# A change to a kernel

A Trainium2 kernel in raw Bass. Each change is traced through the code before it is run; then its result is given, and at the end why.

## The inputs

From the reference program:

~~~python
D_MODEL = 1024
BATCH = 1
SEQ = 256
DEPTH = 2
N_MIXERS = 4
D_FF = 2816
NORM_EPS = 1e-6
ROPE_THETA = 500000.0
ROPE_FRACTION = 4
BLOCK = 128
NEG_INF = -1e30
SWA_HEADS = 16
SWA_KV_HEADS = 2
SWA_HEAD_DIM = 64
SWA_WINDOW = 128
GDN_HEADS = 8
GDN_HEAD_DIM = 128
GDN_CONV = 4
GDN_CHUNK = 64
SSD_D_INNER = 2 * D_MODEL
SSD_HEAD_DIM = 64
SSD_HEADS = SSD_D_INNER // SSD_HEAD_DIM
SSD_GROUPS = 4
SSD_STATE = 128
SSD_CONV = 4
SSD_CHUNK = 128
DIL_PATTERN = ((128, 1), (512, 4), (2048, 16))
DIL_HEADS = 16
DIL_KV_HEADS = 4
DIL_HEAD_DIM = 64
kernel_name = "hybrid_interleaved_swa_gdn_ssd_dilated"
~~~

The reference program's inputs, by name, type and shape:

~~~text
x: float32 [1, 256, 1024]
positions: int32 [1, 256]
l0_norms: float32 [6, 1024]
l0_ffn_w_in: float32 [2, 1024, 5632]
l0_ffn_w_out: float32 [2, 2816, 1024]
a_w_in: float32 [1024, 1280]
a_b_in: float32 [1280]
a_sinks: float32 [16]
a_w_out: float32 [1024, 1024]
l1_norms: float32 [6, 1024]
l1_ffn_w_in: float32 [2, 1024, 5632]
l1_ffn_w_out: float32 [2, 2816, 1024]
b_w_in: float32 [1024, 4112]
b_conv_w: float32 [4, 3072]
b_A_log: float32 [8]
b_dt_bias: float32 [8]
b_norm: float32 [128]
b_w_out: float32 [1024, 1024]
l2_norms: float32 [6, 1024]
l2_ffn_w_in: float32 [2, 1024, 5632]
l2_ffn_w_out: float32 [2, 2816, 1024]
c_w_in: float32 [1024, 5152]
c_conv_w: float32 [4, 3072]
c_conv_b: float32 [3072]
c_dt_bias: float32 [32]
c_A_log: float32 [32]
c_D: float32 [32]
c_norm: float32 [2048]
c_w_out: float32 [2048, 1024]
l3_norms: float32 [6, 1024]
l3_ffn_w_in: float32 [2, 1024, 5632]
l3_ffn_w_out: float32 [2, 2816, 1024]
d_w_in: float32 [1024, 4608]
d_w_out: float32 [1024, 1024]
~~~

## The kernel

This version passes the check below. Parts that the changes do not touch are left out, as marked.

~~~python
from contextlib import ExitStack
import numpy as np
import concourse.bass as bass
from concourse import mybir
F32 = mybir.dt.float32
F32R = mybir.dt.float32r
I32 = mybir.dt.int32
ALU = mybir.AluOpType
ACT = mybir.ActivationFunctionType
AX = mybir.AxisListType
P = 128
D = 1024
KT = D // P
TT = 2
S = TT * P
DFF = 2816
EPS = 1e-6
FC = 256
STEPS = DFF // FC
SLOTS = 3
UNIT = 2048
NH, KVH, DH = 16, 2, 64
GQ = NH // KVH
QC, QKVC = NH * DH, (NH + 2 * KVH) * DH
ROT = DH // 4
HALF = ROT // 2
NEG = -1e30
GH, GD = 8, 128
HG = 4
NG = GH // HG
TAPS = 4
CT = 3 * GH
LEVELS = 7
STAGES = ["ffn", "swa", "ffn", "ffn", "gdn", "ffn"]
UNITS = {"ffn": 3 * STEPS, "swa": 9, "gdn": 21}
INPUTS = {"ffn": 1, "swa": 2, "gdn": 2}
UBASE = [sum(UNITS[s] for s in STAGES[:n]) for n in range(len(STAGES) + 1)]
TBASE = [sum(INPUTS[s] for s in STAGES[:n]) for n in range(len(STAGES) + 1)]
OUT_INPUTS = [TBASE[n] + 1 for n, s in enumerate(STAGES) if s != "ffn"]
FFN_OF = {n: i for i, n in enumerate(n for n, s in enumerate(STAGES) if s == "ffn")}
COEF = [0.5, 1.0, 0.5, 0.5, 1.0, 0.5]
CHUNKS = {1: (1024, "k"), 2: (1536, "k"), 3: (0, "q"), 4: (512, "q"), 5: (2048, "v"), 6: (2560, "v"),
          7: (3072, "z"), 8: (3584, "z")}
PROJ_UNITS = 17
TWO_PI = 2 * np.pi
PI_BELOW = 3.1415925
def build(nc, x, positions, l0_norms, l0_ffn_w_in, l0_ffn_w_out, a_w_in, a_b_in, a_sinks, a_w_out,
# ... lines 48 to 51 left out
    with ExitStack() as ctx:
        def sb(name, shape, dt=F32):
            return ctx.enter_context(nc.sbuf_tensor(name, shape, dt))
        def sem(name):
            return ctx.enter_context(nc.semaphore(name))
# ... lines 57 to 64 left out
        xg = sb("x_gained", [P, TT, D])
# ... lines 66 to 68 left out
        ident = sb("ident", [P, P])
# ... lines 70 to 91 left out
        small = sb("gdn_small", [P, 20, TT, GH])
        PS = ctx.enter_context(nc.psum_tensor("banks", [P, 8, 512], F32))
        def view(at, *shape):
            n = int(np.prod(shape))
            v = arena[:, at:at + n]
            if len(shape) == 2:
                v = v.rearrange("p (a b) -> p a b", a=shape[0])
            if len(shape) == 3:
                v = v.rearrange("p (a b c) -> p a b c", a=shape[0], b=shape[1])
            return v
# ... lines 102 to 109 left out
        pr = view(6400, 3, 384)
# ... lines 111 to 117 left out
        vb = view(2048, TT, D)
        khat = view(4096, TT, D)
# ... lines 120 to 124 left out
        zs = view(12288, TT, D)
# ... lines 126 to 128 left out
        NM = view(15360, 2, 512)
        rT = view(16384, 4, S)
        R1 = view(16384, 2, 512)
        vn1v = [view(8192 + 512 * hg, 512) for hg in range(NG)]
        a1v = [view(9216 + 512 * hg, 512) for hg in range(NG)]
        kbTv = view(10240, TT, D)
        ov = [khat[:, 0, :], vb[:, 0, :]]
        lasth, lastl = xh[:, KT - 2:KT, :], xl[:, KT - 2:KT, :]
        baT = cacc[0:2 * GH, 0, :]
        gpair = {kind: view(11264, D) for kind in ("ffn", "swa")}
        gpair["gdn"] = vb[:, 1, :]
# ... lines 140 to 145 left out
        w_hi, w_lo, w_used = sem("w_hi"), sem("w_lo"), sem("w_used")
        ident_built, tables = sem("ident_built"), sem("tables_built")
        xg_ready, xT_ps, xT_hi, xT_lo = sem("xg_ready"), sem("xT_psum"), sem("xT_hi"), sem("xT_lo")
# ... lines 149 to 156 left out
        sp_ready, qkv_ready, rope_ready = sem("swa_proj"), sem("qkv_ready"), sem("rope_ready")
        sT_ps, sT_done = sem("qkT_psum"), sem("qkT_done")
# ... lines 159 to 172 left out
        qss_done, rq_done, v_done, z_done, zn_done, kd_done = (
            sem("q_sumsq"), sem("q_scale"), sem("v_beta"), sem("z_silu"), sem("z_normed"), sem("k_decayed"))
# ... lines 175 to 177 left out
        y_ps, y_cp, wt_ps, wt_done = sem("y_psum"), sem("y_copied"), sem("wt_psum"), sem("wt_updated")
        c3 = {k: sem("c3_" + k) for k in ("vn0p", "vn0", "o0p", "o0", "s1p", "s1", "zp", "r1", "ap", "a1",
                                         "vn1p", "vn1", "bp", "o1")}
        osq, oss_done, ro_done = sem("o_squared"), sem("o_sumsq"), sem("o_scale")
        def own(eng, s):
            n = [0]
            def link(ins, wait=True):
                n[0] += 1
                ins.then_inc(s, 1)
                if wait:
                    eng.wait_ge(s, n[0])
                return n[0]
            return link
        def tile_done(eng, t, first, n, used):
            if t == 0:
                eng.wait_ge(first, n)
            else:
                eng.wait_ge(w_used, used)
        def order(ti, m):
            return (m % 2, m // 2) if ti in OUT_INPUTS else (m // 2, m % 2)
        def bc(ap, n):
            return ap.unsqueeze(2).to_broadcast([P, ap.shape[1], n])
        def rows(ap, n):
            return ap.unsqueeze(1).to_broadcast([P, n, ap.shape[1]])
        def heads(ap, n=HG):
            return ap.rearrange("p (h d) -> p h d", h=n)
# ... lines 204 to 206 left out
            def slot(u, c, halves):
                if not (isinstance(u, int) and u < SLOTS):
                    sp.wait_ge(w_lo, u - SLOTS + 1)
                for dst, src in halves(raw[:, c % SLOTS, :]):
                    sp.dma_start(dst, src).then_inc(raw_in[c % SLOTS], 16)
            def up(w, j, k0):
                v = w.rearrange("(k p) (s n) -> p k s n", p=P, s=2)
                at = bass.ds(j * FC, FC)
                return lambda r: [(r.rearrange("p (k s n) -> p k s n", k=4, s=2)[:, :, s, :], v[:, k0:k0 + 4, s, at])
                                  for s in range(2)]
            def down(w, r0):
                return lambda r: [(r[:, k * D:(k + 1) * D], w[bass.ds(r0 + k * P, P), :]) for k in range(2)]
            def block(w, k0, nk, c0, nc_):
                v = w.rearrange("(k p) n -> p k n", p=P)
                h = nk // 2
                return lambda r: [(r[:, q * h * nc_:(q + 1) * h * nc_].rearrange("p (k n) -> p k n", k=h),
                                   v[:, k0 + q * h:k0 + (q + 1) * h, c0:c0 + nc_]) for q in range(2)]
            def ffn(base, wi, wo):
                slot(base, 0, up(wi, 0, 0))
                slot(base + 1, 1, up(wi, 0, 4))
                with sp.Fori(1, STEPS) as j:
                    slot(base + j * 3 - 1, 2, up(wi, j, 0))
                    slot(base + j * 3, 0, up(wi, j, 4))
                    slot(base + j * 3 + 1, 1, down(wo, j * FC - FC))
                slot(base + 3 * STEPS - 1, 2, down(wo, (STEPS - 1) * FC))
# ... lines 232 to 254 left out
        def _(pool):
            link = own(pool, pool_own)
            def gain_load(g):
                src = (l0_norms if g < 6 else l1_norms)[g % 6]
                pool.dma_start(gain[:, g % 2, :], src.partition_broadcast(P)).then_inc(gain_in[g % 2], 16)
            def select(v, op, fill, base, pattern, mult):
                link(pool.affine_select(out=v, in_=v, compare_op=op, fill=fill, base=base, pattern=pattern,
                                        channel_multiplier=mult))
            gain_load(0)
            gain_load(1)
            pool.memset(mhalf[:], -0.5)
            pool.memset(ones[:], 1.0)
            link(pool.memset(ident[:], 0.0))
# ... lines 268 to 286 left out
            for i in range(HALF):
                last = pool.memset(es[:, 0, i:i + 1], float(freq[i]))
            last.then_inc(tables, 1)
            def power(out, src, scale, shift, n, final=None):
                v = pwv[:, 0:n]
                link(pool.tensor_scalar(v, src, scale, shift, ALU.mult, ALU.add))
                ins = pool.tensor_tensor(out if final is None else v, v, mhalf[:, 0:n], ALU.pow)
                if final is not None:
                    link(ins)
                    ins = pool.tensor_scalar(out, v, final, None, ALU.mult)
                return ins
            def rope_group(t, c0, nh):
                v = qkv[:, t, c0:c0 + nh * DH].rearrange("p (h d) -> p h d", h=nh)
                x1, x2 = v[:, :, 0:HALF], v[:, :, HALF:ROT]
                tm = [rope[:, i, 0:nh * HALF].rearrange("p (h d) -> p h d", h=nh) for i in range(4)]
                c, s = rows(cs[:, t, :], nh), rows(sn[:, t, :], nh)
                pool.tensor_tensor(tm[0], x1, c, ALU.mult)
                pool.tensor_tensor(tm[1], x2, s, ALU.mult)
                pool.tensor_tensor(tm[2], x2, c, ALU.mult)
                link(pool.tensor_tensor(tm[3], x1, s, ALU.mult))
                pool.tensor_tensor(x1, tm[0], tm[1], ALU.subtract)
                return pool.tensor_tensor(x2, tm[2], tm[3], ALU.add)
# ... lines 309 to 332 left out
            def fl(i):
                return small[:, i, :, :].rearrange("p t h -> p (t h)")
            def gdn():
# ... lines 336 to 352 left out
                def decays():
                    pool.wait_ge(gc_done, 2)
                    pool.tensor_tensor(sm[10], sm[10], sm[9], ALU.subtract).then_inc(gdl, 1)
                    pool.wait_ge(gdl, 1)
                    pool.tensor_scalar(sm[13], sm[9], -1.0, None, ALU.mult).then_inc(gdl, 1)
# ... lines 358 to 384 left out
                for t in range(TT):
                    pool.tensor_tensor(heads(zs[:, t, :], GH), heads(zs[:, t, :], GH), rows(nrm[:], GH),
                                       ALU.mult).then_inc(zn_done, 1)
                pool.wait_ge(kT_ps, 8)
                pool.wait_ge(ekd_done, 1)
                pool.tensor_tensor(heads(khat[:, 1, :], GH), heads(khat[:, 0, :], GH),
                                   bc(small[:, 10, 0, :], GD), ALU.mult).then_inc(kd_done, 1)
                for q in range(4 * LEVELS):
                    level, b = divmod(q, 4)
# ... lines 394 to 400 left out
                        pool.wait_ge(y_ps, q - 5)
                    pool.tensor_tensor(heads(NM[:, q % 2, :]), heads(Nm[:, b, :]), rows(lvl[:, level, :], HG),
                                       ALU.mult).then_inc(nm_ready, 1)
                for t in range(TT):
                    pool.wait_ge(oss_done, t + 1)
                    power(small[:, 19, t, :], small[:, 18, t, :], 1.0 / GD, EPS, GH).then_inc(ro_done, 1)
                    pool.wait_ge(ro_done, t + 1)
            def base_of_next(n, kind):
                if kind == "gdn":
                    pool.wait_ge(c3["r1"], NG)
                pool.wait_ge(gain_in[0], 16 * (n + 2))
                pool.wait_ge(gain_in[1], 16 * (n + 1))
                pool.tensor_tensor(gpair[kind], gain[:, 0, :], gain[:, 1, :], ALU.mult).then_inc(base_ready, 1)
                pool.wait_ge(xT_ps, 4 * TBASE[n + 1])
                for t in range(TT):
                    pool.tensor_tensor(xg[:, t, :], xs[:, t, :], gain[:, 0, :], ALU.mult).then_inc(base_ready, 1)
            for n, kind in enumerate(stages):
                pool.wait_ge(xsq, TT * (n + 1))
                power(rstd[:], xss[:], 1.0 / D, EPS, TT).then_inc(rstd_ready, 1)
                pool.wait_ge(rstd_ready, n + 1)
                if n:
# ... lines 422 to 445 left out
        def _(act):
# ... lines 447 to 456 left out
            def hi(u, c, n=UNIT):
                if isinstance(u, int) and u >= total:
                    return
                third = (u - c % 3) // 3 if isinstance(u, int) else None
                act.wait_ge(raw_in[c % 3], 32 * (third + 1))
                if u >= SLOTS:
                    act.wait_ge(w_used, u - SLOTS + 1)
                act.activation(whi[:, c % 3, 0:n], raw[:, c % 3, 0:n], ACT.Copy).then_inc(w_hi, 1)
            def hi_loop(base, j, c):
                act.wait_ge(raw_in[c % 3], j * 32 + 32 * (base // 3 + c // 3 + 1))
                act.wait_ge(w_used, j * 3 + (base + c - SLOTS + 1))
                act.activation(whi[:, c % 3, :], raw[:, c % 3, :], ACT.Copy).then_inc(w_hi, 1)
            def turned(ti, m):
                t, h = order(ti, m)
                act.wait_ge(xT_ps, 4 * ti + m + 1)
                act.activation(xh[:, 4 * h:4 * h + 4, t * P:(t + 1) * P], heads(PS[:, 6 + h, :]),
                               ACT.Copy).then_inc(xT_hi, 1)
            def square_y(n, t):
                tile_done(act, t, y_ready, n + 1, UBASE[n + 1])
                act.wait_ge(xsq, TT * n + t + 1)
                act.activation(junk[:, t, :].rearrange("p (a b) -> p a b", a=2), PS[:, 2 * t:2 * t + 2, :],
                               ACT.Square, accum_out=yss[:, t:t + 1]).then_inc(ysq, 1)
# ... lines 479 to 506 left out
                def silu(j):
                    for t in range(TT):
                        if t == 0:
                            act.wait_ge(h_ready, j + (STEPS * f + 1))
                        elif isinstance(j, int):
                            act.wait_ge(w_used, base + (3 * j + 1 if j else 2))
                        else:
                            act.wait_ge(w_used, j * 3 + (base + 1))
                        act.activation(sg[:, t, :], PS[:, 4 + t, 0:FC], ACT.Silu,
                                       scale=rstd[:, t:t + 1]).then_inc(silu_done, 1)
                def turn(j, high=hTh[:, :, :]):
                    act.wait_ge(hT_ps, j + (STEPS * f + 1))
                    act.activation(high.rearrange("p k s -> p (k s)"), PS[:, 6, :], ACT.Copy).then_inc(hT_hi, 1)
# ... lines 520 to 540 left out
            def swa(n):
# ... lines 542 to 546 left out
                def turn(e):
                    act.wait_ge(sT_ps, e + 1)
                    if e == 0:
                        act.activation(kT.rearrange("p k s -> p (k s)"), PS[:, 6, :], ACT.Copy).then_inc(sT_done, 1)
                    else:
                        act.activation(qT[:, 2 * e - 2:2 * e, :].rearrange("p k s -> p (k s)"),
                                       PS[:, 6 + e % 2, :], ACT.Copy).then_inc(sT_done, 1)
                def sink_exp(kv):
                    act.wait_ge(snk_in, kv + 1)
                    v = es[:, :, kv * GQ:(kv + 1) * GQ]
                    act.activation(v, v, ACT.Exp).then_inc(es_done, 1)
# ... lines 558 to 560 left out
                for h in range(NH):
                    if h == 4:
                        hi(base + 7, 7)
                    if h == GQ + 1:
                        sink_exp(0)
                    if h == 2:
                        turn(3)
                        turn(4)
                    act.wait_ge(s_masked, 2 * h + 2)
# ... lines 570 to 581 left out
            def gdn(n):
                base = UBASE[n]
                def f(i):
                    return small[:, i, :, :]
# ... lines 586 to 656 left out
                for b in range(4):
                    act.wait_ge(t0_ps, b + 1)
                    act.activation(Tm[:, 4 * b:4 * b + 4, :], heads(PS[:, 6 + b % 2, :]), ACT.Copy).then_inc(t0_done, 1)
                for q in range(4 * (LEVELS - 1)):
                    act.wait_ge(y_ps, q + 1)
                    if q >= 2:
                        act.wait_ge(wt_ps, q - 1)
                    act.activation(Dm[:, q % 2, :], PS[:, q % 2, :], ACT.Copy).then_inc(y_cp, 1)
                for hg in range(NG):
                    act.wait_ge(c3["vn0p"], hg + 1)
                    act.activation(Dm[:, hg, :], PS[:, hg, :], ACT.Copy).then_inc(c3["vn0"], 1)
                for hg in range(NG):
                    act.wait_ge(c3["s1p"], hg + 1)
                    act.activation(NM[:, hg, :], PS[:, 4 + hg, :], ACT.Copy).then_inc(c3["s1"], 1)
                for hg in range(NG):
                    act.wait_ge(c3["vn1p"], hg + 1)
                    act.activation(vn1v[hg], PS[:, 2 + hg, :], ACT.Copy).then_inc(c3["vn1"], 1)
                for t in range(TT):
                    act.wait_ge(c3["o0"] if t == 0 else c3["o1"], NG)
                    act.activation(kbTv[:, t, :], ov[t], ACT.Square).then_inc(osq, 1)
                for m in range(4):
                    turned(TBASE[n] + 1, m)
                for c in range(20, 22):
# ... lines 680 to 686 left out
        def _(pe):
            def mm3(dst, sh, sl, wh, wl, start, stop):
                pe.matmul(dst, sh, wh, start=start, stop=False)
                pe.matmul(dst, sh, wl, start=False, stop=False)
                return pe.matmul(dst, sl, wh, start=False, stop=stop)
            def turn_x(ti, m):
                t, h = order(ti, m)
                pe.wait_ge(xg_ready, 4 * ti + m + 1)
                if t:
                    pe.wait_ge(xT_lo, 4 * ti + (m if ti in OUT_INPUTS else m - 1))
                for k in range(4):
                    last = pe.transpose(PS[:, 6 + h, k * P:(k + 1) * P],
                                        xg[:, t, (4 * h + k) * P:(4 * h + k + 1) * P], ident[:])
                last.then_inc(xT_ps, 1)
            def wide(c, t, bank, ncol, nk, k0, start, stop, ks=None):
                wh = whi[:, c % 3, 0:nk * ncol].rearrange("p (k n) -> p k n", k=nk)
                wl = wlo[:, c % 3, 0:nk * ncol].rearrange("p (k n) -> p k n", k=nk)
                for k in ks or range(nk):
                    tok = slice(t * P, (t + 1) * P)
                    last = mm3(bank, xh[:, k0 + k, tok], xl[:, k0 + k, tok], wh[:, k, :], wl[:, k, :],
                               start and k == 0, stop and k == nk - 1)
                return last
# ... lines 709 to 721 left out
            def begin(n):
                ti = TBASE[n]
                if n == 0:
                    turn_x(ti, 0)
                turn_x(ti, 1)
                pe.wait_ge(w_lo, UBASE[n] + 1)
                pe.wait_ge(xT_lo, 4 * ti + 1)
            def turn_next(n):
                if n + 1 < len(stages):
                    turn_x(TBASE[n + 1], 0)
            def ffn(n):
                f, base, ti = FFN_OF[n], UBASE[n], TBASE[n]
                def up(c, t, k0):
                    return wide(c, t, PS[:, 4 + t, :], 512, 4, k0, k0 == 0, k0 == 4)
                def turn(j):
                    pe.wait_ge(g_done, j * 2 + (2 * STEPS * f + 2))
                    for k in range(2):
                        for t in range(TT):
                            last = pe.transpose(PS[:, 6, k * S + t * P:k * S + (t + 1) * P],
                                                gated[:, t, k * P:(k + 1) * P], ident[:])
                    last.then_inc(hT_ps, 1)
                def up_step(j):
                    pe.wait_ge(w_lo, j * 3 + base)
                    for t in range(TT):
                        pe.wait_ge(g_done, j * 2 + (2 * STEPS * f + t - 1))
                        last = up(2, t, 0)
                    last.then_inc(w_used, 1)
                    turn(j - 1)
                    pe.wait_ge(w_lo, j * 3 + (base + 1))
                    up(0, 0, 4).then_inc(h_ready, 1)
                    up(0, 1, 4).then_inc(w_used, 1)
                def step(j, first):
                    up_step(j)
                    pe.wait_ge(w_lo, j * 3 + (base + 2))
                    pe.wait_ge(hT_lo, j + STEPS * f)
                    for t in range(TT):
                        last = down(1, t, hTh, hTl, first, False)
                    last.then_inc(w_used, 1)
                def first_tile():
                    up(0, 0, 0)
                    pe.wait_ge(w_lo, base + 2)
                    pe.wait_ge(xT_lo, 4 * ti + 2)
                    wide(1, 0, PS[:, 4, :], 512, 4, 4, False, False, (0, 1))
                    turn_x(ti, 2)
                    wide(1, 0, PS[:, 4, :], 512, 4, 4, False, True, (2, 3)).then_inc(h_ready, 1)
                    turn_x(ti, 3)
# ... lines 768 to 784 left out
                pe.wait_ge(hT_lo, STEPS * f + j + 1)
                down(2, 0, lasth, lastl, False, True).then_inc(y_ready, 1)
                down(1, 1, hTh, hTl, False, False).then_inc(w_used, 1)
                down(2, 1, lasth, lastl, False, True, (0,))
                turn_next(n)
                down(2, 1, lasth, lastl, False, True, (1,)).then_inc(w_used, 1)
            def out_proj(n, c0, turned=False):
                base, ti = UBASE[n], TBASE[n] + 1
                def part(i, t, ks=(0, 1)):
                    pe.wait_ge(xT_lo, 4 * ti + 2 * (i // 2) + t + 1)
                    return down(c0 + i, t, xh[:, 2 * i:2 * i + 2, :], xl[:, 2 * i:2 * i + 2, :], i == 0, i == 3,
                                ks)
                if not turned:
                    turn_x(ti, 0)
                    turn_x(ti, 1)
                for i in range(2):
                    pe.wait_ge(w_lo, base + c0 + i + 1)
                    part(i, 0)
                    if i == 0:
                        pe.wait_ge(xg_ready, 4 * ti + 4)
                        turn_x(ti, 2)
                    part(i, 1).then_inc(w_used, 1)
                    if i == 0:
                        turn_x(ti, 3)
                pe.wait_ge(w_lo, base + c0 + 3)
                part(2, 0)
                pe.wait_ge(w_lo, base + c0 + 4)
                part(3, 0).then_inc(y_ready, 1)
                part(2, 1).then_inc(w_used, 1)
                part(3, 1, (0,))
                turn_next(n)
                part(3, 1, (1,)).then_inc(w_used, 1)
            def swa(n):
                base, ti = UBASE[n], TBASE[n]
                vcol = QC + P
                def turn_q(e):
                    for i in range(2):
                        for t in range(TT):
                            pair = 2 * e - 2 + i
                            last = pe.transpose(PS[:, 6 + e % 2, i * S + t * P:i * S + (t + 1) * P],
                                                qkv[:, t, pair * P:(pair + 1) * P], ident[:])
                    last.then_inc(sT_ps, 1)
                def scores(h):
                    pair, po, kv = h // 2, (h % 2) * DH, h // GQ
                    pe.wait_ge(sT_done, 3 if h < GQ else 5)
                    if h >= 2:
                        pe.wait_ge(s_masked, 2 * (h - 1))
                    q, k = qT[po:po + DH, pair, :], kT[po:po + DH, kv, :]
                    pe.matmul(PS[:, h % 2, 0:P], q[:, 0:P], k[:, 0:P], start=True, stop=True)
                    pe.matmul(PS[:, h % 2, P:384], q[:, P:S], k, start=True, stop=True).then_inc(s_ready, 1)
                kvbank = [PS[:, 4 + t, 0:2 * P] for t in range(TT)]
                begin(n)
                wide(0, 0, kvbank[0], 2 * P, KT, 0, True, False, range(4))
                pe.wait_ge(xT_lo, 4 * ti + 2)
                wide(0, 0, kvbank[0], 2 * P, KT, 0, False, True, range(4, KT)).then_inc(sp_ready, 1)
                pe.wait_ge(w_lo, base + 2)
                pe.wait_ge(ys_done, n)
# ... lines 842 to 850 left out
                for c in range(2, 5):
# ... lines 852 to 858 left out
                    if c == 4:
                        pe.wait_ge(sT_done, 3)
                        pe.wait_ge(qkv_ready, 4)
                        scores(0)
                        scores(1)
                    wide(c, 1, PS[:, 2 * chunk + 1, :], 512, 4, 4 * h, h == 0, h == 1).then_inc(w_used, 1)
                    if c == 3:
                        pe.wait_ge(rope_ready, 2)
# ... lines 867 to 872 left out
                        pe.transpose(PS[:, 7, 0:TAPS * CT], cwr[0:TAPS * CT, :],
                                     ident[0:TAPS * CT, 0:TAPS * CT]).then_inc(cw_ps, 1)
                        pe.wait_ge(rope_ready, 4)
                        pe.wait_ge(cw_done, 1)
                        turn_q(1)
                        pe.wait_ge(sT_done, 1)
                        turn_q(2)
                for step in range(2, NH + 3):
                    if step == 2:
                        pe.wait_ge(rope_ready, 6)
                        pe.wait_ge(sT_done, 2)
                        turn_q(3)
                        pe.wait_ge(sT_done, 3)
                        turn_q(4)
                        pe.wait_ge(qkv_ready, 6)
                    if step < NH:
                        scores(step)
                    g = step - 2
                    if 0 <= g < NH:
                        pe.wait_ge(p_ready, g + 1)
                        if g >= 2:
                            pe.wait_ge(pT_done, g - 1)
                        for i in range(3):
                            last = pe.transpose(PS[:, 2 + g % 2, i * P:(i + 1) * P], pr[:, g % 3, i * P:(i + 1) * P],
                                                ident[:])
                        last.then_inc(pT_ps, 1)
                    g = step - 3
                    if g >= 0:
                        pe.wait_ge(pT_done, g + 1)
                        if g == 0:
                            pe.wait_ge(sT_done, 5)
                        kv = g // GQ
                        v = slice(vcol + kv * DH, vcol + (kv + 1) * DH)
# ... lines 906 to 908 left out
                        pe.matmul(PS[:, 6 + kv, at], pT[:, g % 2, 2 * P:384], qkv[:, 1, v],
                                  start=False, stop=True).then_inc(pv_done, 1)
                    if step == NH - 1:
                        pe.wait_ge(xg_ready, 4 * ti + 6)
                        turn_x(ti + 1, 0)
                    if step == NH:
                        turn_x(ti + 1, 1)
                out_proj(n, 5, True)
            def gdn(n):
                base, ti = UBASE[n], TBASE[n]
                g_flat = small[:, 8, :, :].rearrange("p t h -> p (t h)")
                def col(i):
                    return slice(i * P, (i + 1) * P)
                def four(bank, lhs, rhs, start=True):
                    for i in range(HG):
                        last = pe.matmul(PS[:, bank, col(i)], lhs(i), rhs(i), start=start, stop=True)
                    return last
                def turn_chunk(c):
                    pe.wait_ge(ch_evac, 2 * c)
                    if c > 1:
                        pe.wait_ge(conv_done, 4 * (c - 1))
                    for i in range(4):
                        for t in range(TT):
                            at = (i % 2) * S + t * P
                            last = pe.transpose(PS[:, 6 + i // 2, at:at + P], stage[:, t, col(i)], ident[:])
                        if i % 2:
                            last.then_inc(fT_ready, 1)
# ... lines 936 to 1069 left out
                for hg in range(NG):
                    four(hg, lambda i: Wm[:, 8 * hg + i, :], lambda i: vb[:, 0, (hg * HG + i) * P:(hg * HG + i + 1) * P]
                         ).then_inc(c3["vn0p"], 1)
                pe.wait_ge(kd_done, 1)
                for hg in range(NG):
                    pe.wait_ge(c3["vn0"], hg + 1)
                    four(4 + hg, lambda i: khat[:, 1, (hg * HG + i) * P:(hg * HG + i + 1) * P],
                         lambda i: Dm[:, hg, col(i)]).then_inc(c3["s1p"], 1)
                for hg in range(NG):
                    four(2 + hg, lambda i: PTm[:, 2 * hg, col(i)], lambda i: Dm[:, hg, col(i)]).then_inc(c3["o0p"], 1)
                for hg in range(NG):
                    pe.wait_ge(c3["s1"], hg + 1)
                    four(6 + hg, lambda i: kbT[:, hg * HG + i, P:S], lambda i: NM[:, hg, col(i)]).then_inc(c3["zp"], 1)
                for hg in range(NG):
                    four(hg, lambda i: gqT[:, hg * HG + i, P:S], lambda i: NM[:, hg, col(i)]).then_inc(c3["ap"], 1)
                for hg in range(NG):
                    pe.wait_ge(c3["r1"], hg + 1)
                    pe.wait_ge(c3["o0"], hg + 1)
                    four(2 + hg, lambda i: Wm[:, 8 * hg + 4 + i, :], lambda i: R1[:, hg, col(i)]
                         ).then_inc(c3["vn1p"], 1)
                for hg in range(NG):
                    pe.wait_ge(c3["vn1"], hg + 1)
                    four(4 + hg, lambda i: PTm[:, 2 * hg + 1, col(i)], lambda i: vn1v[hg][:, col(i)]
                         ).then_inc(c3["bp"], 1)
                out_proj(n, PROJ_UNITS)
            pe.wait_ge(ident_built, 1)
# ... lines 1096 to 1098 left out
        def _(dve):
            link = own(dve, dve_own)
            def lo(u, c):
                if isinstance(u, int) and u >= total:
                    return
                dve.wait_ge(w_hi, u + 1)
                dve.tensor_tensor(wlo[:, c % 3, :], raw[:, c % 3, :], whi[:, c % 3, :], ALU.subtract).then_inc(w_lo, 1)
            def turned(ti, m):
                t, h = order(ti, m)
                dve.wait_ge(xT_hi, 4 * ti + m + 1)
                at = (slice(None), slice(4 * h, 4 * h + 4), slice(t * P, (t + 1) * P))
                dve.tensor_tensor(xl[at], heads(PS[:, 6 + h, :]), xh[at], ALU.subtract).then_inc(xT_lo, 1)
            def scaled(n, t, g, out, h):
                dve.wait_ge(yrs_ready, TT * n + t + 1)
                return link(dve.scalar_tensor_tensor(out=out, in0=PS[:, 2 * t + h, :], scalar=yrs[:, t:t + 1],
                                                     in1=g[:, h * 512:h * 512 + 512], op0=ALU.mult, op1=ALU.mult),
                            wait=False)
# ... lines 1116 to 1144 left out
            def next_input(n, t):
                dve.wait_ge(base_ready, 3 * (n + 1))
                if t:
                    dve.wait_ge(xg_ready, 4 * TBASE[n + 1] + 2)
                made = [scaled(n, t, gpair[stages[n]], tmp[:, h, :], h) for h in range(2)]
                for h in range(2):
                    cols = slice(h * 512, h * 512 + 512)
                    dve.wait_ge(dve_own, made[h])
                    dve.tensor_tensor(xg[:, t, cols], tmp[:, h, :], xg[:, t, cols], ALU.add).then_inc(xg_ready, 1)
# ... lines 1154 to 1193 left out
                def mul(j):
                    for t in range(TT):
                        dve.wait_ge(silu_done, j * 2 + (2 * STEPS * f + t + 1))
                        dve.scalar_tensor_tensor(out=gated[:, t, :], in0=PS[:, 4 + t, FC:2 * FC],
                                                 scalar=rstd[:, t:t + 1], in1=sg[:, t, :],
                                                 op0=ALU.mult, op1=ALU.mult).then_inc(g_done, 1)
                def turn(j, high=hTh[:, :, :], low=hTl[:, :, :]):
                    dve.wait_ge(hT_hi, j + (STEPS * f + 1))
                    flat = "p k s -> p (k s)"
                    dve.tensor_tensor(low.rearrange(flat), PS[:, 6, :], high.rearrange(flat),
                                      ALU.subtract).then_inc(hT_lo, 1)
# ... lines 1205 to 1221 left out
            def swa(n):
                base = UBASE[n]
                scale = -DH ** -0.5
                def masked(h):
                    dve.wait_ge(s_ready, h + 1)
                    if h >= 2:
                        dve.wait_ge(p_ready, h - 1)
                    for t, cols in enumerate((slice(0, P), slice(P, 384))):
                        dve.tensor_tensor_reduce(out=sc[:, h % 2, cols], in0=PS[:, h % 2, cols],
                                                 in1=smask[:, cols], scale=scale, scalar=nsink[:, h:h + 1],
                                                 op0=ALU.add, op1=ALU.min,
                                                 accum_out=nm[:, t, h:h + 1]).then_inc(s_masked, 1)
                def normed(kv):
                    hs = slice(kv * GQ, (kv + 1) * GQ)
                    dve.wait_ge(den_done, kv + 1)
                    link(dve.reciprocal(es[:, :, hs], rl[:, :, hs]))
                    dve.wait_ge(pv_done, GQ * (kv + 1))
                    for t in range(TT):
                        dve.tensor_tensor(heads(xg[:, t, kv * 512:kv * 512 + 512], GQ),
                                          heads(PS[:, 4 + 2 * t + kv, :], GQ), bc(es[:, t, hs], DH), ALU.mult
                                          ).then_inc(xg_ready, 1)
                def rows_out(g, bank, c0, nc_, used, tiles=range(TT)):
                    for t in tiles:
                        tile_done(dve, t, sp_ready, g + 1, used)
                        dve.scalar_tensor_tensor(out=qkv[:, t, c0:c0 + nc_], in0=PS[:, bank(t), 0:nc_],
                                                 scalar=rstd[:, t:t + 1], in1=bias[:, c0:c0 + nc_],
                                                 op0=ALU.mult, op1=ALU.add).then_inc(qkv_ready, 1)
                dve.wait_ge(rstd_ready, n + 1)
                rows_out(0, lambda t: 4 + t, QC, QKVC - QC, base + 1)
                lo(base + 3, 3)
                lo(base + 4, 4)
                rows_out(1, lambda t: t, 0, 512, base + 3)
                lo(base + 5, 5)
                lo(base + 6, 6)
                dve.wait_ge(cw_ps, 1)
                dve.tensor_copy(cw[:], PS[:, 7, 0:TAPS * CT]).then_inc(cw_done, 1)
                rows_out(2, lambda t: 2 + t, 512, 512, base + 5, (0,))
                masked(0)
                masked(1)
                rows_out(2, lambda t: 2 + t, 512, 512, base + 5, (1,))
# ... lines 1262 to 1280 left out
            def gdn(n):
                base = UBASE[n]
                def f(i):
                    return small[:, i, :, :]
# ... lines 1285 to 1361 left out
                for r in range(nq):
# ... lines 1363 to 1366 left out
                        dve.tensor_tensor(v, v, heads(PS[:, 4 + r % 2, :]), ALU.subtract)
                    v = Wm[:, 4 * b:4 * b + 4, :]
                    dve.tensor_tensor(v, v, heads(PS[:, 2 + r % 2, :]), ALU.subtract).then_inc(wt_done, 1)
                dve.wait_ge(rq_done, 4)
                dve.wait_ge(eg_done, 1)
                for hg in range(NG):
                    hs, cols = slice(hg * HG, hg * HG + HG), slice(hg * 512, hg * 512 + 512)
                    dve.wait_ge(c3["o0p"], hg + 1)
                    dve.tensor_tensor(heads(khat[:, 0, cols]), heads(PS[:, 2 + hg, :]), bc(small[:, 17, 0, hs], GD),
                                      ALU.mult).then_inc(c3["o0"], 1)
                for hg in range(NG):
                    hs, cols = slice(hg * HG, hg * HG + HG), slice(hg * 512, hg * 512 + 512)
                    dve.wait_ge(c3["zp"], hg + 1)
                    link(dve.tensor_tensor(heads(R1[:, hg, :]), heads(PS[:, 6 + hg, :]), bc(small[:, 11, 1, hs], GD),
                                           ALU.mult))
                    dve.tensor_tensor(R1[:, hg, :], vb[:, 1, cols], R1[:, hg, :], ALU.subtract
                                      ).then_inc(c3["r1"], 1)
                for hg in range(NG):
                    hs = slice(hg * HG, hg * HG + HG)
                    dve.wait_ge(c3["ap"], hg + 1)
                    dve.tensor_tensor(heads(a1v[hg]), heads(PS[:, hg, :]), bc(small[:, 11, 1, hs], GD),
                                      ALU.mult).then_inc(c3["a1"], 1)
                for hg in range(NG):
                    hs, cols = slice(hg * HG, hg * HG + HG), slice(hg * 512, hg * 512 + 512)
                    dve.wait_ge(c3["bp"], hg + 1)
                    dve.wait_ge(c3["a1"], hg + 1)
                    link(dve.tensor_tensor(a1v[hg], PS[:, 4 + hg, :], a1v[hg], ALU.add))
                    dve.tensor_tensor(heads(vb[:, 0, cols]), heads(a1v[hg]), bc(small[:, 17, 1, hs], GD),
                                      ALU.mult).then_inc(c3["o1"], 1)
                for t in range(TT):
                    dve.wait_ge(osq, t + 1)
                    dve.tensor_reduce(small[:, 18, t, :], heads(kbTv[:, t, :], GH), AX.X, ALU.add
                                      ).then_inc(oss_done, 1)
                dve.wait_ge(zn_done, TT)
                for hg in range(NG):
                    hs, cols = slice(hg * HG, hg * HG + HG), slice(hg * 512, hg * 512 + 512)
                    for t in range(TT):
                        dve.wait_ge(ro_done, t + 1)
                        link(dve.tensor_tensor(heads(ov[t][:, cols]), heads(ov[t][:, cols]),
                                               bc(small[:, 19, t, hs], GD), ALU.mult))
                        dve.tensor_tensor(xg[:, t, cols], ov[t][:, cols], zs[:, t, cols], ALU.mult
                                          ).then_inc(xg_ready, 1)
                for m in range(4):
                    turned(TBASE[n] + 1, m)
                for c in range(20, 22):
                    lo(base + c, c)
            for n, kind in enumerate(stages):
# ... lines 1414 to 1417 left out
            for t in range(TT):
# ... lines 1419 to 1421 left out
                for h in range(2):
                    cols = slice(h * 512, h * 512 + 512)
                    dve.wait_ge(dve_own, made[h])
                    dve.tensor_tensor(xs[:, t, cols], xs[:, t, cols], tmp[:, h, :], ALU.add).then_inc(x_out, 1)
_INS = ["x", "positions", "l0_norms", "l0_ffn_w_in", "l0_ffn_w_out", "a_w_in", "a_b_in", "a_sinks", "a_w_out",
        "l1_norms", "l1_ffn_w_in", "l1_ffn_w_out", "b_w_in", "b_conv_w", "b_A_log", "b_dt_bias", "b_norm", "b_w_out"]
def kernel(**inputs):
# ... lines 1429 to 1434 left out
    for name in _INS:
        a = _np.ascontiguousarray(inputs[name])
        arrays[f"in_{name}"] = a
        args.append(nc.dram_tensor(f"in_{name}", a.shape, _mybir.dt.from_np(a.dtype), kind="ExternalInput").ap())
    o = nc.dram_tensor("out_0", (1, S, D), F32, kind="ExternalOutput").ap()
# ... lines 1440 to 1443 left out
~~~

## The check

Each version is built for the chip and then run in the instruction-level simulator with its race detector on. The run must end, and the outputs must be finite and agree with the reference within bounds. A version can fail by a data race, a semaphore race, a deadlock, NaN or inf, wrong values, a read of memory that it has not written, or a refusal by the build. The simulator fills memory that was never written with NaN and refuses most reads of bytes that still belong to an earlier tile. The race detector takes semaphore waits and drains, with what follows from them, as order. Queue order serves between TensorE's matmuls and transposes, except in the row-tile case below; on another engine it does not order a compute instruction's write after an earlier compute instruction's read, whatever the distance. It also counts as data races, when nothing orders them, two engines on one PSUM bank and 32-partition quadrant, reads included; two matmuls from different row tiles of one tiling mode into one bank and quadrant; and two Pool instructions in which different Q7 cores both read or both write the same 16 partitions, the cores being counted from each operand's start partition. A wait on an engine's compute instruction covers its earlier compute instructions. Most reads of SBUF or PSUM bytes last written under another tensor's name are refused, padding included.

## Change 1, to the kernel above

~~~diff
--- before.py
+++ after.py
@@ -25,6 +25,7 @@
 ROT = DH // 4
 HALF = ROT // 2
 NEG = -1e30
+QBANK = [6, 4, 7, 5, 6]
 GH, GD = 8, 128
 HG = 4
 NG = GH // HG
@@ -131,8 +132,8 @@
         R1 = view(16384, 2, 512)
         vn1v = [view(8192 + 512 * hg, 512) for hg in range(NG)]
         a1v = [view(9216 + 512 * hg, 512) for hg in range(NG)]
-        kbTv = view(10240, TT, D)
         ov = [khat[:, 0, :], vb[:, 0, :]]
+        osqv = [khat[:, 1, :], view(11264, D)]
         lasth, lastl = xh[:, KT - 2:KT, :], xl[:, KT - 2:KT, :]
         baT = cacc[0:2 * GH, 0, :]
         gpair = {kind: view(11264, D) for kind in ("ffn", "swa")}
@@ -178,6 +179,7 @@
         y_ps, y_cp, wt_ps, wt_done = sem("y_psum"), sem("y_copied"), sem("wt_psum"), sem("wt_updated")
         c3 = {k: sem("c3_" + k) for k in ("vn0p", "vn0", "o0p", "o0", "s1p", "s1", "zp", "r1", "ap", "a1",
                                          "vn1p", "vn1", "bp", "o1")}
+        gated1 = sem("o_gated1")
         osq, oss_done, ro_done = sem("o_squared"), sem("o_sumsq"), sem("o_scale")
         def own(eng, s):
             n = [0]
@@ -261,7 +263,6 @@
                 link(pool.affine_select(out=v, in_=v, compare_op=op, fill=fill, base=base, pattern=pattern,
                                         channel_multiplier=mult))
             gain_load(0)
-            gain_load(1)
             pool.memset(mhalf[:], -0.5)
             pool.memset(ones[:], 1.0)
             link(pool.memset(ident[:], 0.0))
@@ -287,6 +288,7 @@
             for i in range(HALF):
                 last = pool.memset(es[:, 0, i:i + 1], float(freq[i]))
             last.then_inc(tables, 1)
+            gain_load(1)
             def power(out, src, scale, shift, n, final=None):
                 v = pwv[:, 0:n]
                 link(pool.tensor_scalar(v, src, scale, shift, ALU.mult, ALU.add))
@@ -401,10 +403,15 @@
                         pool.wait_ge(y_ps, q - 5)
                     pool.tensor_tensor(heads(NM[:, q % 2, :]), heads(Nm[:, b, :]), rows(lvl[:, level, :], HG),
                                        ALU.mult).then_inc(nm_ready, 1)
-                for t in range(TT):
-                    pool.wait_ge(oss_done, t + 1)
-                    power(small[:, 19, t, :], small[:, 18, t, :], 1.0 / GD, EPS, GH).then_inc(ro_done, 1)
-                    pool.wait_ge(ro_done, t + 1)
+                link(pool.tensor_tensor(sm[14], sm[17], sm[17], ALU.mult))
+                for m in range(2 * NG):
+                    t, hg = divmod(m, NG)
+                    hs = slice(hg * HG, hg * HG + HG)
+                    pool.wait_ge(oss_done, m + 1)
+                    r = small[:, 19, t, hs]
+                    link(pool.tensor_tensor(r, small[:, 18, t, hs], small[:, 14, t, hs], ALU.mult))
+                    link(power(r, r, 1.0 / GD, EPS, HG))
+                    pool.tensor_tensor(r, r, small[:, 17, t, hs], ALU.mult).then_inc(ro_done, 1)
             def base_of_next(n, kind):
                 if kind == "gdn":
                     pool.wait_ge(c3["r1"], NG)
@@ -550,7 +557,7 @@
                         act.activation(kT.rearrange("p k s -> p (k s)"), PS[:, 6, :], ACT.Copy).then_inc(sT_done, 1)
                     else:
                         act.activation(qT[:, 2 * e - 2:2 * e, :].rearrange("p k s -> p (k s)"),
-                                       PS[:, 6 + e % 2, :], ACT.Copy).then_inc(sT_done, 1)
+                                       PS[:, QBANK[e], :], ACT.Copy).then_inc(sT_done, 1)
                 def sink_exp(kv):
                     act.wait_ge(snk_in, kv + 1)
                     v = es[:, :, kv * GQ:(kv + 1) * GQ]
@@ -563,7 +570,7 @@
                         hi(base + 7, 7)
                     if h == GQ + 1:
                         sink_exp(0)
-                    if h == 2:
+                    if h == 3:
                         turn(3)
                         turn(4)
                     act.wait_ge(s_masked, 2 * h + 2)
@@ -669,11 +676,15 @@
                     act.wait_ge(c3["s1p"], hg + 1)
                     act.activation(NM[:, hg, :], PS[:, 4 + hg, :], ACT.Copy).then_inc(c3["s1"], 1)
                 for hg in range(NG):
+                    act.wait_ge(c3["o0p"], hg + 1)
+                    act.activation(osqv[0][:, hg * 512:hg * 512 + 512], PS[:, 2 + hg, :], ACT.Square
+                                   ).then_inc(osq, 1)
+                for hg in range(NG):
                     act.wait_ge(c3["vn1p"], hg + 1)
                     act.activation(vn1v[hg], PS[:, 2 + hg, :], ACT.Copy).then_inc(c3["vn1"], 1)
-                for t in range(TT):
-                    act.wait_ge(c3["o0"] if t == 0 else c3["o1"], NG)
-                    act.activation(kbTv[:, t, :], ov[t], ACT.Square).then_inc(osq, 1)
+                for hg in range(NG):
+                    act.wait_ge(c3["o1"], hg + 1)
+                    act.activation(osqv[1][:, hg * 512:hg * 512 + 512], a1v[hg], ACT.Square).then_inc(osq, 1)
                 for m in range(4):
                     turned(TBASE[n] + 1, m)
                 for c in range(20, 22):
@@ -796,16 +807,16 @@
                                 ks)
                 if not turned:
                     turn_x(ti, 0)
-                    turn_x(ti, 1)
                 for i in range(2):
                     pe.wait_ge(w_lo, base + c0 + i + 1)
                     part(i, 0)
-                    if i == 0:
-                        pe.wait_ge(xg_ready, 4 * ti + 4)
-                        turn_x(ti, 2)
-                    part(i, 1).then_inc(w_used, 1)
-                    if i == 0:
-                        turn_x(ti, 3)
+                if not turned:
+                    turn_x(ti, 1)
+                pe.wait_ge(xg_ready, 4 * ti + 4)
+                turn_x(ti, 2)
+                part(0, 1).then_inc(w_used, 1)
+                turn_x(ti, 3)
+                part(1, 1).then_inc(w_used, 1)
                 pe.wait_ge(w_lo, base + c0 + 3)
                 part(2, 0)
                 pe.wait_ge(w_lo, base + c0 + 4)
@@ -821,12 +832,12 @@
                     for i in range(2):
                         for t in range(TT):
                             pair = 2 * e - 2 + i
-                            last = pe.transpose(PS[:, 6 + e % 2, i * S + t * P:i * S + (t + 1) * P],
+                            last = pe.transpose(PS[:, QBANK[e], i * S + t * P:i * S + (t + 1) * P],
                                                 qkv[:, t, pair * P:(pair + 1) * P], ident[:])
                     last.then_inc(sT_ps, 1)
                 def scores(h):
                     pair, po, kv = h // 2, (h % 2) * DH, h // GQ
-                    pe.wait_ge(sT_done, 3 if h < GQ else 5)
+                    pe.wait_ge(sT_done, (2 if h < 4 else 3) if h < GQ else 5)
                     if h >= 2:
                         pe.wait_ge(s_masked, 2 * (h - 1))
                     q, k = qT[po:po + DH, pair, :], kT[po:po + DH, kv, :]
@@ -873,18 +884,17 @@
                         pe.transpose(PS[:, 7, 0:TAPS * CT], cwr[0:TAPS * CT, :],
                                      ident[0:TAPS * CT, 0:TAPS * CT]).then_inc(cw_ps, 1)
                         pe.wait_ge(rope_ready, 4)
+                        pe.wait_ge(qkv_ready, 2)
+                        turn_q(1)
                         pe.wait_ge(cw_done, 1)
-                        turn_q(1)
-                        pe.wait_ge(sT_done, 1)
                         turn_q(2)
                 for step in range(2, NH + 3):
                     if step == 2:
+                        pe.wait_ge(qkv_ready, 6)
+                    if step == 3:
                         pe.wait_ge(rope_ready, 6)
-                        pe.wait_ge(sT_done, 2)
                         turn_q(3)
-                        pe.wait_ge(sT_done, 3)
                         turn_q(4)
-                        pe.wait_ge(qkv_ready, 6)
                     if step < NH:
                         scores(step)
                     g = step - 2
@@ -1085,6 +1095,7 @@
                 for hg in range(NG):
                     pe.wait_ge(c3["r1"], hg + 1)
                     pe.wait_ge(c3["o0"], hg + 1)
+                    pe.wait_ge(osq, hg + 1)
                     four(2 + hg, lambda i: Wm[:, 8 * hg + 4 + i, :], lambda i: R1[:, hg, col(i)]
                          ).then_inc(c3["vn1p"], 1)
                 for hg in range(NG):
@@ -1252,9 +1263,9 @@
                 lo(base + 4, 4)
                 rows_out(1, lambda t: t, 0, 512, base + 3)
                 lo(base + 5, 5)
-                lo(base + 6, 6)
                 dve.wait_ge(cw_ps, 1)
                 dve.tensor_copy(cw[:], PS[:, 7, 0:TAPS * CT]).then_inc(cw_done, 1)
+                lo(base + 6, 6)
                 rows_out(2, lambda t: 2 + t, 512, 512, base + 5, (0,))
                 masked(0)
                 masked(1)
@@ -1367,47 +1378,57 @@
                         dve.tensor_tensor(v, v, heads(PS[:, 4 + r % 2, :]), ALU.subtract)
                     v = Wm[:, 4 * b:4 * b + 4, :]
                     dve.tensor_tensor(v, v, heads(PS[:, 2 + r % 2, :]), ALU.subtract).then_inc(wt_done, 1)
-                dve.wait_ge(rq_done, 4)
                 dve.wait_ge(eg_done, 1)
-                for hg in range(NG):
-                    hs, cols = slice(hg * HG, hg * HG + HG), slice(hg * 512, hg * 512 + 512)
+                dve.wait_ge(zn_done, TT)
+                def part_of(hg):
+                    return slice(hg * HG, hg * HG + HG), slice(hg * 512, hg * 512 + 512)
+                def sumsq(t, hg):
+                    hs, cols = part_of(hg)
+                    dve.wait_ge(osq, 2 * t + hg + 1)
+                    dve.tensor_reduce(small[:, 18, t, hs], heads(osqv[t][:, cols]), AX.X, ALU.add).then_inc(oss_done, 1)
+                def output(t, hg):
+                    hs, cols = part_of(hg)
+                    dve.wait_ge(ro_done, 2 * t + hg + 1)
+                    dve.tensor_tensor(heads(xg[:, t, cols]), heads(ov[t][:, cols]), bc(small[:, 19, t, hs], GD),
+                                      ALU.mult).then_inc(xg_ready, 1)
+                for hg in range(NG):
+                    hs, cols = part_of(hg)
                     dve.wait_ge(c3["o0p"], hg + 1)
-                    dve.tensor_tensor(heads(khat[:, 0, cols]), heads(PS[:, 2 + hg, :]), bc(small[:, 17, 0, hs], GD),
-                                      ALU.mult).then_inc(c3["o0"], 1)
-                for hg in range(NG):
-                    hs, cols = slice(hg * HG, hg * HG + HG), slice(hg * 512, hg * 512 + 512)
+                    dve.tensor_tensor(khat[:, 0, cols], PS[:, 2 + hg, :], zs[:, 0, cols], ALU.mult
+                                      ).then_inc(c3["o0"], 1)
+                for hg in range(NG):
+                    hs, cols = part_of(hg)
                     dve.wait_ge(c3["zp"], hg + 1)
                     link(dve.tensor_tensor(heads(R1[:, hg, :]), heads(PS[:, 6 + hg, :]), bc(small[:, 11, 1, hs], GD),
                                            ALU.mult))
                     dve.tensor_tensor(R1[:, hg, :], vb[:, 1, cols], R1[:, hg, :], ALU.subtract
                                       ).then_inc(c3["r1"], 1)
                 for hg in range(NG):
-                    hs = slice(hg * HG, hg * HG + HG)
+                    sumsq(0, hg)
+                for hg in range(NG):
+                    hs, cols = part_of(hg)
                     dve.wait_ge(c3["ap"], hg + 1)
                     dve.tensor_tensor(heads(a1v[hg]), heads(PS[:, hg, :]), bc(small[:, 11, 1, hs], GD),
                                       ALU.mult).then_inc(c3["a1"], 1)
-                for hg in range(NG):
-                    hs, cols = slice(hg * HG, hg * HG + HG), slice(hg * 512, hg * 512 + 512)
+                output(0, 0)
+                for hg in range(NG):
                     dve.wait_ge(c3["bp"], hg + 1)
                     dve.wait_ge(c3["a1"], hg + 1)
-                    link(dve.tensor_tensor(a1v[hg], PS[:, 4 + hg, :], a1v[hg], ALU.add))
-                    dve.tensor_tensor(heads(vb[:, 0, cols]), heads(a1v[hg]), bc(small[:, 17, 1, hs], GD),
-                                      ALU.mult).then_inc(c3["o1"], 1)
-                for t in range(TT):
-                    dve.wait_ge(osq, t + 1)
-                    dve.tensor_reduce(small[:, 18, t, :], heads(kbTv[:, t, :], GH), AX.X, ALU.add
-                                      ).then_inc(oss_done, 1)
-                dve.wait_ge(zn_done, TT)
-                for hg in range(NG):
-                    hs, cols = slice(hg * HG, hg * HG + HG), slice(hg * 512, hg * 512 + 512)
-                    for t in range(TT):
-                        dve.wait_ge(ro_done, t + 1)
-                        link(dve.tensor_tensor(heads(ov[t][:, cols]), heads(ov[t][:, cols]),
-                                               bc(small[:, 19, t, hs], GD), ALU.mult))
-                        dve.tensor_tensor(xg[:, t, cols], ov[t][:, cols], zs[:, t, cols], ALU.mult
-                                          ).then_inc(xg_ready, 1)
-                for m in range(4):
-                    turned(TBASE[n] + 1, m)
+                    dve.tensor_tensor(a1v[hg], PS[:, 4 + hg, :], a1v[hg], ALU.add).then_inc(c3["o1"], 1)
+                for hg in range(NG):
+                    hs, cols = part_of(hg)
+                    sumsq(1, hg)
+                    dve.wait_ge(c3["o1"], hg + 1)
+                    dve.tensor_tensor(vb[:, 0, cols], a1v[hg], zs[:, 1, cols], ALU.mult).then_inc(gated1, 1)
+                    if hg == 0:
+                        turned(TBASE[n] + 1, 0)
+                dve.wait_ge(gated1, NG)
+                output(1, 0)
+                output(0, 1)
+                turned(TBASE[n] + 1, 1)
+                output(1, 1)
+                turned(TBASE[n] + 1, 2)
+                turned(TBASE[n] + 1, 3)
                 for c in range(20, 22):
                     lo(base + c, c)
             for n, kind in enumerate(stages):
~~~

### Trace

1. Hunks in order.
- `QBANK = [6, 4, 7, 5, 6]`: q-transpose banks by `e`.
- `kbTv` removed; `osqv = [khat[:, 1, :], view(11264, D)]` added.
- New semaphore `gated1`.
- Pool: `gain_load(1)` moves behind the table memsets.
- Pool gdn tail: `sm[14] = sm[17]²`, four trips on `oss_done`/`ro_done`, slots 14, 17, 18, 19.
- ACT swa `turn` reads `QBANK[e]`; `turn(3)`, `turn(4)` move from h=2 to h=3.
- ACT gdn: new Square of `PS[:, 2 + hg, :]` behind `o0p`; Square of `a1v[hg]` behind `o1`; `osq` counts to 4.
- PE `out_proj`: `part` and `turn_x` reordered.
- PE swa: `turn_q` banks, `scores` threshold, waits in c==3, `turn_q(3)`, `turn_q(4)` at step 3.
- PE gdn: `vn1p` also waits on `osq`.
- DVE swa: `cw` copy moves before `lo(base + 6, 6)`.
- DVE gdn tail rewritten; `dve.wait_ge(rq_done, 4)` removed.

2. Banks 2 and 3 in the gdn tail. PE writes them with `four(2 + hg, ... PTm ...).then_inc(c3["o0p"], 1)`: `o0p`=1 after bank 2, `o0p`=2 after bank 3. Two readers follow:
- DVE: `dve.wait_ge(c3["o0p"], hg + 1)`, then `tensor_tensor(khat[:, 0, cols], PS[:, 2 + hg, :], zs[:, 0, cols])`, incrementing `o0`.
- ACT (new): `act.wait_ge(c3["o0p"], hg + 1)`, then `activation(osqv[0][...], PS[:, 2 + hg, :], ACT.Square)`, incrementing `osq`.

Both read the whole bank, 128 partitions × 512 fp32, so all four quadrants. Does anything order one after the other?

3. What the ACT Square at hg=0 has seen. The printed ACT waits before it are `t0_ps`, `y_ps`, `wt_ps`, `vn0p` 1..2, `s1p` 1..2, `o0p` 1. PE increments `s1p` and `o0p` after waiting on `kd_done` and `vn0`, from Pool and ACT. The first printed PE wait on `o0` is in the `vn1p` loop, four loops later. So no chain from the DVE read of bank 2 reaches the Square. Earlier left-out waits cannot supply one, since that read itself waits on `o0p`.

4. What the DVE read at hg=0 has seen. It follows `eg_done`, `zn_done` ≥ 2 and `o0p` ≥ 1. The first DVE wait on `osq` is `sumsq(0, 0)`, placed after the `o0` and `r1` loops. `zn_done` comes from Pool before `kd_done`, well ahead of `o0p`. Nothing puts the Square before the DVE read either. At hg=1 the same holds for bank 3 with `o0p`=2: ACT's second Square waits only on `o0p`, and DVE's second read too. The added `pe.wait_ge(osq, hg + 1)` protects both readers against the later `vn1p` overwrite, but it does not order the readers against each other. In the passing code ACT read these banks only after `vn1p`, which followed `o0`. The Trainium skill, page "PSUM — Partial Sum Buffer", states that two different engines on one bank and quadrant at once raise a collision error, a ScalarE read against a VectorE read included, and the check counts this as a data race. The two reads are unordered on every schedule.

5. Earlier in time: the swa banks. c==3: `turn_q(1)` writes bank 4, last read by `rows_out(0, 4 + t)`, increments `qkv_ready` 1 and 2; `pe.wait_ge(qkv_ready, 2)` closes it. `turn_q(2)` writes bank 7, read by the `cw` copy; `pe.wait_ge(cw_done, 1)` precedes it. Step 3: `turn_q(3)` writes bank 5, covered by the same `qkv_ready` wait. `turn_q(4)` writes bank 6, read by ACT `turn(0)`; `sT_done` ≥ 3 at c==4 covers it. PV writes at g=0 (step 3) follow `pe.wait_ge(sT_done, 5)`, so banks 4, 5, 6 have been copied out by then. Some PV lines are left out.

6. swa counts. `scores(h)` for h<4 uses pairs 0, 1, written by `turn(1)`, which makes `sT_done`=2; h=4..7 uses `turn(2)` (3); h≥8 needs 5. Can step 3 deadlock? PE step 2: `scores(2)` needs `s_masked` ≥ 2; transposes need `p_ready` ≥ 1. Step 3: `turn_q(3)`, `turn_q(4)`, `scores(3)` needs `s_masked` ≥ 4, `p_ready` ≥ 2, then `pT_done` ≥ 1 and `sT_done` ≥ 5. ACT reaches h=3 after h=2, which needs `s_masked` ≥ 6, from `masked(2)` after `s_ready` 3 of step 2. `sT_ps` 4 and 5 come at the start of step 3. The printed lines form no cycle; the producer of `pT_done` is left out.

7. `out_proj`, with `order` m = 0..3 giving (t,h) = (0,0), (1,0), (0,1), (1,1). `part(0,0)` and `part(1,0)` need `xT_lo` 4ti+1. `turn_x(ti,1)` rewrites bank 6 after `xT_lo` ≥ 4ti+1. `turn_x(ti,2)` writes bank 7; `turn_x(ti,3)` rewrites it after `xT_lo` ≥ 4ti+3. `w_used` still increments once per unit, unit 0 after `part(0,1)`, unit 1 after `part(1,1)`. `part(1,0)` needs `w_lo` base+c0+2 with no `w_used` for c0; three slots allow that.

8. gdn `xg_ready` order: `output(0,0)`, `(1,0)`, `(0,1)`, `(1,1)` give 4ti+1..4ti+4, matching `order`. `turned(…,0)` needs `turn_x(ti,0)`, which needs only `output(0,0)`. `turned(…,1)` needs `xg_ready` 4ti+2, already issued. `output(1,1)` precedes `turned(…,2)`, so PE's wait for 4ti+4 is met. `ro_done` index 2t+hg+1 matches Pool's `divmod(m, NG)`; `output(1,0)` needs 3, from `sumsq(1,0)`. No cycle here.

9. New buffers. `osqv[0]` is `khat[:, 1, :]`, read by the `s1p` matmuls; ACT has waited `s1p` ≥ 2 before writing it. `osqv[1]` is arena 11264..12287, inside the old `kbTv` range 10240..12287, written after `o1`, which follows `bp` and so the `zp` and `ap` matmuls. `gpair["gdn"]` is `vb[:, 1, :]`, so no overlap there. `a1v[hg]` is only read after `o1`, by ACT and DVE, in SBUF. `output(0, hg)` reads `khat[:, 0]`: the chain `o0` → `vn1p` → `bp` covers hg=1; for `output(0,0)` later `link` waits on DVE cover the earlier write.

10. Pool and values. The new code forms r = s·(ss·s²/GD + EPS)^-0.5 with s in slot 17, equal to the old scale followed by the RMS factor; `zs` is applied earlier, which commutes. `power` writes `pwv[:, 0:4]` with links between steps. The dropped `rq_done` wait moves the reads of slot 17 to Pool; the writer of slot 17, the definition of `sm` and other users of slot 14 are left out. `gain_load(1)` keeps its count on `gain_in[1]`.

11. Weighing. The swa, `out_proj` and count changes close on printed waits. Steps 2 to 4 show ACT and DVE reading bank 2, then bank 3, behind the same `o0p` value with no order between them, certain on every schedule and met before the rest of the gdn tail. The version is forecast to fail with a PSUM bank conflict, a data race.

Verdict before the run: it fails with a data race (chance of passing: 4 in 100).

### Result

The version failed with a data race.

~~~text
PsumBankConflict: PSUM bank conflict (core 0): Activation READ(banks) and the earlier DVE READ(banks) both use PSUM bank 2, partitions 0-31, and nothing orders them: the earlier instruction is DVE instruction #566 and engine Activation is only synchronized with DVE instructions through #565.
Prior Instruction I-6113 : DVE TensorTensor wait:S[c3_o0p]>=1 out=[dt.float32@mixer_arena_set+4096:[[17408, 128], [1, 512]]] in=[dt.float32@banks_set+1024:[[4096, 128], [1, 512]], dt.float32@mixer_arena_set+12288:[[17408, 128], [1, 512]]] op=AluOpType.mult  update:S[c3_o0]++1
Current Instruction I-1759 : ACT Activation wait:S[c3_o0p]>=1 out=[dt.float32@mixer_arena_set+5120:[[17408, 128], [1, 512]]] in=[dt.float32@banks_set+1024:[[4096, 128], [1, 512]], 0, 1, 0] func=ActivationFunctionType.Square  update:S[o_squared]++1
~~~

## Trying a fix

Steps 2 to 4 found this: DVE #566, I-6113, and Activation I-1759 both read bank 2 behind `c3_o0p` >= 1, unordered; bank 3 repeats it. Square must wait on `o0`, which implies `o0p`; making DVE wait on `osq` would hold back `r1` behind ACT.

~~~diff
--- before.py
+++ after.py
@@ -677,5 +677,5 @@
                     act.activation(NM[:, hg, :], PS[:, 4 + hg, :], ACT.Copy).then_inc(c3["s1"], 1)
                 for hg in range(NG):
-                    act.wait_ge(c3["o0p"], hg + 1)
+                    act.wait_ge(c3["o0"], hg + 1)
                     act.activation(osqv[0][:, hg * 512:hg * 512 + 512], PS[:, 2 + hg, :], ACT.Square
                                    ).then_inc(osq, 1)
~~~

`o0` reaches hg + 1 when the DVE read of bank 2 + hg completes, so both conflicts close. DVE needs no `osq` before `sumsq(0, 0)`, and PE issues `o0p` without waiting for Square, so no cycle arises. No count changes. The printed swa, projection and buffer orders hold; the main risk is a fault hidden behind this one in left-out users of slots 14 and 17 or of arena 11264. Chance of passing: 83 in 100.

The patched version passed the check.

The run confirms that waiting on `o0` orders ACT's Square after DVE's read in banks 2 and 3, and that no further fault shows in the check; nothing was run on a chip. The patch cures the fault and gives up the overlap of the two reads in one bank, which is not allowed. `pe.wait_ge(osq, hg + 1)` must stay, since DVE's `o0` says nothing of the Square's completion; PE's wait on `o0` in that loop is now implied by it.

## Why change 1 failed

The deciding rule is in the Trainium skill, page "PSUM — Partial Sum Buffer": two engines may not use one bank and 32-partition quadrant at once, reads included. In the earlier passing kernel ACT read banks 2 and 3 in this tail behind `vn1p`, which PE issued after `pe.wait_ge(c3["o0"], hg + 1)`.

A chip would be harmed whenever the two reads overlap: that page reports the collision error with status 1004 and mostly wrong data for colliding readers (not run for this kernel).

The trace in hindsight. Steps 2 to 4 decided it. Two details are off, and neither changes the verdict. In step 3 the `vn1p` loop comes three loops after the `o0p` loop; four is the count from `s1p`. In step 4 the added `pe.wait_ge(osq, hg + 1)` protects only the ACT read, while the DVE read is protected by the existing `pe.wait_ge(c3["o0"], hg + 1)`. The bank 3 pair of step 4 was not reported, as the run stopped at bank 2; the patched version orders it too, at hg=1. Steps 5 and 6 rested partly on left-out PV lines and the unseen producer of `pT_done`; step 10 on the unseen writer of slot 17 and the definition of `sm`. The patched version passed with the bank choices, the counts and the Pool tail unchanged, so those doubts close in the simulator.

To carry over. When a change brings a second engine to a PSUM bank and 32-partition quadrant, as reader or writer, check that waits put one access after the other's completion, directly or through another engine. A shared wait on the producer, or a wait by the next writer on both readers, leaves the two reads unordered.
